# A change to a kernel

A Trainium2 kernel in raw Bass. Each change is traced through the code before it is run; then its result is given, and at the end why.

## The inputs

From the reference program:

~~~python
D_MODEL = 1024
BATCH = 1
SEQ = 1024
DEPTH = 1
DEC_BATCH = 8
DEC_SEQ = 4
PAST_LEN = 2048
PAGE_SIZE = 128
D_MIX = D_MODEL
D_A = D_MIX // 2
N_BLK_A = 8
BLK_W_A = D_A // N_BLK_A
CONV_W = 4
RG_C = 8.0
D_B = D_MIX - D_A
HEAD_DIM = 64
N_HEADS_B = D_B // HEAD_DIM
DILATED_CFG = ((128, 1), (512, 4), (2048, 16))
WIN_MAX = max(w for w, _ in DILATED_CFG)
Q_BLK = 128
ROPE_THETA = 10000.0
N_GROUPS = 4
N_EXP_PER_GROUP = 4
N_EXPERTS = N_GROUPS * N_EXP_PER_GROUP
TOP_K_INNER = 2
D_EXPERT = 512
DN_ALPHA = (2.0 * DEPTH) ** 0.25
DN_BETA = (8.0 * DEPTH) ** -0.25
LN_EPS = 1e-5
NEG_INF = -1e30
kernel_name = "hymba_rglru_dilated_hmoe_step"
F32 = jnp.float32
~~~

The reference program's inputs, by name, type and shape:

~~~text
x_prompt: float32 [1, 1024, 1024]
x_sample: float32 [8, 4, 1024]
state_conv: float32 [8, 3, 512]
state_rglru: float32 [8, 512]
cache_win_k: float32 [8, 2048, 8, 64]
cache_win_v: float32 [8, 2048, 8, 64]
c_prompt: float32 [1, 1024]
c_sample: float32 [8, 1024]
w_ada: float32 [1024, 6144]
b_ada: float32 [6144]
w_in: float32 [1024, 2560]
conv_w: float32 [4, 512]
conv_b: float32 [512]
w_rg_a: float32 [8, 64, 64]
b_rg_a: float32 [8, 64]
w_rg_x: float32 [8, 64, 64]
b_rg_x: float32 [8, 64]
rg_lambda: float32 [512]
g_norm_a: float32 [512]
g_norm_b: float32 [512]
w_out: float32 [1024, 1024]
ln1_g: float32 [1024]
ln1_b: float32 [1024]
w_router_group: float32 [1024, 4]
b_router_group: float32 [4]
w_router_expert: float32 [4, 1024, 4]
b_router_expert: float32 [4, 4]
w_exp_gate: float32 [16, 1024, 512]
w_exp_up: float32 [16, 1024, 512]
w_exp_down: float32 [16, 512, 1024]
ln2_g: float32 [1024]
ln2_b: float32 [1024]
~~~

## The kernel

This version passes the check below. Parts that the changes do not touch are left out, as marked.

~~~python
import math
from contextlib import ExitStack
import numpy as np
import concourse.bass as bass
from concourse import mybir
F32 = mybir.dt.float32
F32R = mybir.dt.float32r
I32 = mybir.dt.int32
ALU = mybir.AluOpType
ACT = mybir.ActivationFunctionType
X = mybir.AxisListType.X
P = 128
D = 1024
KD = D // P
SEQ = 1024
NT = SEQ // P
B = 8
TS = 4
NS = B * TS
TOK = SEQ + NS
DA = 512
CT = DA // P
DB = 512
# ... lines 24 to 26 left out
PAST = 2048
NMOD = 6
NSEQ = 1 + B
MW = 512
QUAD = 4
# ... lines 32 to 44 left out
NEAR = 512
FARM = (PAST - NEAR) // 16
SKEYS = NEAR + TS * FARM + NS
def aligned(offset):
    return (offset + 31) // 32 * 32
def ds(a, n):
    return bass.ds(a, n)
class Sem:
    def __init__(self, sem, unit=1, credit=0):
        self.sem, self.unit, self.credit = sem, unit, credit
    def at(self, events):
        value = (events + self.credit) * self.unit
        assert not isinstance(value, int) or value > 0, "no wait is needed here"
        return value
# ... lines 59 to 71 left out
        self.outer, self.per = self.base + self.n, per
# ... lines 73 to 77 left out
def block_semaphores(nc, ctx):
    taken = []
    def new(name):
        taken.append(nc.alloc_semaphore(name))
# ... lines 82 to 87 left out
def program(nc, a, out, dram):
    ctx = ExitStack()
    with ctx:
        def alloc(c):
            return lambda name, shape, dt=F32: c.enter_context(nc.sbuf_tensor(name, shape, dt))
        sb = alloc(ctx)
# ... lines 94 to 102 stand in the diff
            sbl = alloc(late)
            at_a = aligned(nc.sbuf_base)
            gelu_in = sbl("gelu_in", [P, CT, TOK])
            ssq = sbl("ssq", [P, NT + 1, CT])
            with ExitStack() as c2:
                sb2 = alloc(c2)
                at_q = aligned(nc.sbuf_base)
                qT = sb2("qT", [P, PAIRS, TOK])
                kT = sb2("kT", [P, PAIRS, TOK])
                at_v = aligned(nc.sbuf_base)
                v = sb2("v", [P, NT + 1, DB])
                front(nc, a, out, dram, ident, cols, silu, gelu_in, ssq, qT, kT, v, at_q, at_v, s_cache)
                at_b = aligned(nc.sbuf_base)
# ... lines 116 to 121 stand in the diff
                         for n, at in (("yah", at_q), ("ybh", at_q + 4 * CT * TOK), ("yal", at_a), ("ybl", at_b))}
                sampling(nc, a, ident, qT, kT, v, gelu_in, ybT, ssq, at_v, split, ring0, s_ring0, s_wo)
                mixing(nc, a, out, dram, ident, cols, gelu_in, ybT, ssq, logits, at_v, split, ring0, s_wo, s_rows)
        with ExitStack() as c4:
            sb4 = alloc(c4)
            route = {
                "w": sb4("w12", [P, 2, NT + 1]),
                "slot": sb4("slot_i", [P, 2, NT + 1], I32),
                "expert": sb4("expert_i", [1, SLOT_TILES], I32),
                "end": sb4("end_i", [1, NE], I32),
# ... lines 132 to 137 stand in the diff
                ew = {
                    "gate": sb5("e_wg", [P, KD, FE]),
                    "up": sb5("e_wu", [P, KD, FE]),
                    "down": sb5("e_wd", [P, KF, D]),
                    "s_gate": Sem(new_sem("e_wgate"), 16),
# ... lines 143 to 150 stand in the diff
    RING, RAW = 6, 2
    PIECE = 4 * P * KD
    NSR = B * (CONVW - 1) + B
    NTAIL = B * TS + (CONVW - 1) + 1 + B
# ... lines 155 to 158 left out
    HALF = MW // 2
# ... lines 160 to 166 left out
    with ExitStack() as ctx:
        new_sem = block_semaphores(nc, ctx)
        sb = lambda n, s, dt=F32: ctx.enter_context(nc.sbuf_tensor(n, s, dt))
        ps = lambda n, s: ctx.enter_context(nc.psum_tensor(n, s, F32))
        place = lambda n, s, offset: nc.alloc_sbuf_tensor_at(n, s, F32, offset=offset)
        S = lambda n, unit=1: Sem(new_sem(n), unit)
# ... lines 173 to 202 left out
        rows = place("rows", [40, P], at_wl + 5 * PIECE + 3072)
        mod = place("mod", [P, 2, HALF], at_wl + 3 * PIECE)
        slot = lambda i: at_q + 4 * TOK * i
# ... lines 206 to 215 left out
        s_x = [S(f"n_x{i}", 16) for i in range(4)]
        s_ak = [[S(f"n_a{h}{k}", 16) for k in range(KD)] for h in range(2)]
        s_rows = S("n_rows", 16)
# ... lines 219 to 234 left out
        s_mm = S("n_mm")
# ... lines 236 to 377 left out
        def _(pe):
# ... lines 379 to 387 left out
            def modulate(h, k):
                pe.wait_ge(s_ak[h][k].sem, s_ak[h][k].at(1))
                if h == 1 and k == 0:
                    pe.wait_ge(s_mod.sem, s_mod.at(1))
                for j in range(QUAD):
                    last = nc.tensor.matmul(psQ[QROWS * j:QROWS * (j + 1), 0:HALF], cT[:, k, :], wada[h][k][:, j * HALF:(j + 1) * HALF],
                                            start=(k == 0), stop=(k == KD - 1))
                last.then_inc(s_mm.sem, s_mm.unit)
# ... lines 396 to 706 left out
        def _(v):
# ... lines 708 to 819 left out
            v.wait_ge(s_bias.sem, s_bias.at(QUAD))
            v.wait_ge(s_xe.sem, s_xe.at(NTT))
            v.wait_ge(s_xv.sem, s_xv.at(NTT))
            for h in range(2):
                v.wait_ge(s_mm.sem, s_mm.at(KD * (h + 1)))
                nc.vector.tensor_tensor(mod[:, h, :], psQ[:, 0:HALF], bias[:, h, :], ALU.add).then_inc(s_mod.sem, s_mod.unit)
# ... lines 826 to 879 left out
def attention(nc, a, out, dram, ident, silu, qT, kT, v_all, ybT, ring0, s_ring0):
    FIRST = 2 * D // MW
    GROUPS = (NMOD * D // MW - FIRST) // QUAD
    RING = 4
    STEPS = PAIRS * NT
    PIECES = GROUPS * KD
    assert STEPS == 2 * PIECES
    HALF = 4
    with ExitStack() as ctx:
        new_sem = block_semaphores(nc, ctx)
        sb = lambda n, s, dt=F32: ctx.enter_context(nc.sbuf_tensor(n, s, dt))
        ps = lambda n, s: ctx.enter_context(nc.psum_tensor(n, s, F32))
        S = lambda n, unit=1: Sem(new_sem(n), unit)
# ... lines 893 to 899 left out
        rden = sb("rden", [P, 2, 2])
        psS = ps("a_psS", [P, 2, 2, 512])
# ... lines 902 to 908 stand in the diff
        s_in = S("a_in", 16)
        s_cp = S("a_cp", 16)
        s_cT = S("a_cT")
        s_mw = [S(f"a_mw{p}", 16) for p in range(RING)]
        s_mb = S("a_mb", 16)
        s_mz = S("a_mz")
        s_mm = S("a_mm")
# ... lines 916 to 930 left out
        rows = [divmod(s, NT) for s in range(STEPS)]
        chunks = [(t + HALF) // HALF for _, t in rows]
# ... lines 933 to 935 left out
        cv = a["cache_win_v"].rearrange("b s h d -> b s (h d)")
        ok, ov = (out[n].rearrange("b s h d -> b s (h d)") for n in ("k_s", "v_s"))
        def width(t, c):
            return min(HALF, t + 1 - HALF * c)
        @block.sync
        def _(sp):
# ... lines 942 to 947 stand in the diff
                if n >= RING:
                    sp.wait_ge(s_mm.sem, s_mm.at(n - RING + 1))
                at = (FIRST + QUAD * g) * MW
                sp.dma_start(wring[:, n % RING, :], w_ada[:, k, at:at + QUAD * MW]).then_inc(s_mw[n % RING].sem, s_mw[n % RING].unit)
                if n < GROUPS:
# ... lines 953 to 964 stand in the diff
        @block.gpsimd
        def _(pool):
# ... lines 967 to 971 left out
        def _(pe):
            def scores(s):
                p, t = rows[s]
# ... lines 975 to 995 left out
            def turn_divisor(s):
                pe.wait_ge(s_rb.sem, s_rb.at(s + 1))
                nc.tensor.transpose(psY[:, 1, :], rB[:, s % 2, :, :].rearrange("p h d -> p (h d)"), ident[:, :]).then_inc(s_rt.sem, s_rt.unit)
# ... lines 999 to 1009 left out
            def modulate(n):
                g, k = divmod(n, KD)
                pe.wait_ge(s_mw[n % RING].sem, s_mw[n % RING].at(n // RING + 1))
                if k == 0 and g > 0:
                    pe.wait_ge(s_me.sem, s_me.at(g))
                for j in range(QUAD):
                    last = nc.tensor.matmul(psM[QROWS * j:QROWS * (j + 1), :], cT[:, k, :], wring[:, n % RING, j * MW:(j + 1) * MW],
                                            start=(k == 0), stop=(k == KD - 1))
                last.then_inc(s_mm.sem, s_mm.unit)
            scores(0)
            scores(1)
            pe.wait_ge(s_cT.sem, s_cT.at(2))
# ... lines 1022 to 1029 stand in the diff
                    turn_divisor(s - 1)
                if chunks[s] == 2:
# ... lines 1032 to 1035 left out
        def _(v):
            def mask(s, c):
                p, t = rows[s]
# ... lines 1039 to 1064 left out
            def spread(s):
# ... lines 1066 to 1068 left out
                nc.vector.tensor_copy(rB[:, s % 2, :, :], rden[:, s % 2, :].unsqueeze(2).to_broadcast([P, 2, HD])).then_inc(s_rb.sem, s_rb.unit)
# ... lines 1070 to 1077 left out
            for s in range(STEPS):
# ... lines 1079 to 1084 left out
                    write(s - 1)
                if s + 2 < STEPS and chunks[s + 2] == 2:
# ... lines 1087 to 1094 stand in the diff
            write(STEPS - 1)
        @block.scalar
        def _(act):
            def exponential(s, hh):
                t = rows[s][1]
# ... lines 1100 to 1108 left out
            def copy_even(s, c):
# ... lines 1110 to 1114 left out
                nc.scalar.copy(pT[:, s % 2, 0, HALF * c:HALF * c + m, :], psT[:, 0, 0:m, :]).then_inc(s_tc[0].sem, s_tc[0].unit)
            def divisor(s):
# ... lines 1117 to 1119 left out
                nc.scalar.copy(rD[:, s % 2, :], psY[:, 1, :]).then_inc(s_rc.sem, s_rc.unit)
# ... lines 1121 to 1133 left out
            for g in range(GROUPS):
                act.wait_ge(s_me.sem, s_me.at(g + 1))
                for j in range(QUAD):
                    at = (FIRST + QUAD * g + j) * MW
                    act.dma_start(dram["mod"][:, at:at + MW], mod[QROWS * j:QROWS * j + NSEQ, g, :]).then_inc(s_mo.sem, s_mo.unit)
            act.wait_ge(s_mo.sem, s_mo.at(GROUPS * QUAD))
def sampling(nc, a, ident, qT, kT, v_all, ya, ybT, ssq, at_v, split, ring0, s_ring0, s_wo):
    G = B // 4
    KT_ = 8
    RING = 10
    PIECES = 8 * 2 * G
    NPC = 4 * 2 * G
    NW = 4
    with ExitStack() as ctx:
        new_sem = block_semaphores(nc, ctx)
        sb = lambda n, s, dt=F32: ctx.enter_context(nc.sbuf_tensor(n, s, dt))
# ... lines 1150 to 1156 stand in the diff
        kTs = sb("s_kTs", [P, 2, 4, PAIRS, P])
        qz = sb("s_qz", [P, B, PAIRS, NS])
        kown = sb("s_kown", [P, PAIRS, NS])
        bias = sb("s_bias", [P, SKEYS])
        lg = sb("s_lg", [P, SKEYS])
        pT = sb("s_pT", [P, KT_ + 1, P])
        own = sb("s_own", [P, DB])
        om = sb("s_om", [P, DB])
# ... lines 1165 to 1173 left out
        psS = ps("s_psS", [P, 2, 512])
        psP = ps("s_psP", [P, 4, P])
# ... lines 1176 to 1182 stand in the diff
        s_tp = S("s_tp")
        s_ka = S("s_ka")
# ... lines 1185 to 1187 left out
        s_lg = S("s_slg")
# ... lines 1189 to 1193 left out
        s_r = S("s_r")
# ... lines 1195 to 1212 left out
        near = [P] * 4 + [FARM] * 4
        at = [0, P, 2 * P, 3 * P] + [NEAR + FARM * i for i in range(4)]
# ... lines 1215 to 1221 stand in the diff
            kind, rest = divmod(n, NPC)
            g, h, c = rest // 8, rest // 4 % 2, rest % 4
# ... lines 1224 to 1226 left out
        def rows_of(n):
            kind, rest = divmod(n, NPC)
            return a[("cache_win_k", "cache_win_v")[kind]][4 * (rest // 8) + rest % 4].rearrange("s h d -> s (h d)")
        @block.sync
        def _(sp):
            sp.dma_start(bias[:, :], a["k_sbias"][:, 0, :]).then_inc(s_b.sem, s_b.unit)
            def load(n):
                if n >= RING:
                    s, value = consumed(n - RING)
                    sp.wait_ge(s.sem, s.at(value))
                if n // 4 % 2 == 0:
# ... lines 1238 to 1244 stand in the diff
                if n == 18:
                    sp.wait_ge(s_lg.sem, s_lg.at(1))
# ... lines 1247 to 1263 left out
        def _(pe):
            def turn(u, h):
# ... lines 1266 to 1270 left out
                for cc in range(2):
                    piece = k_piece(g, i // 4, 2 * h + cc)
                    if i % 4 == 0:
                        pe.wait_ge(s_ring[piece % RING].sem, s_ring[piece % RING].at(piece // RING + 1))
# ... lines 1275 to 1277 left out
            def scores(u):
# ... lines 1279 to 1283 left out
                if i == 0 and g >= 1:
                    pe.wait_ge(s_lg.sem, s_lg.at(g))
# ... lines 1286 to 1313 left out
            def values(g, part):
                if part == 0:
                    pe.wait_ge(s_pc.sem, s_pc.at(3 * g + 3))
                    if g >= 1:
                        pe.wait_ge(s_lg.sem, s_lg.at(2))
                for i in range(4) if part == 0 else range(4, KT_ + 1):
                    for c in range(4):
                        if i < KT_:
                            piece = v_piece(g, i // 4, c)
                            if i % 4 == 0:
                                pe.wait_ge(s_ring[piece % RING].sem, s_ring[piece % RING].at(piece // RING + 1))
# ... lines 1325 to 1333 left out
            def select(g):
                pe.wait_ge(s_om.sem, s_om.at(g + 1))
                pe.wait_ge(s_in.sem, s_in.at(2))
                pe.wait_ge(s_lg.sem, s_lg.at(G))
# ... lines 1338 to 1382 left out
        def _(act):
# ... lines 1384 to 1413 left out
            nc.scalar.copy(weights[1][0:FARM, 4:8, :], turn_to[1][1][0:FARM, :, :]).then_inc(s_pc.sem, s_pc.unit)
# ... lines 1415 to 1417 left out
        def _(v):
# ... lines 1419 to 1425 left out
            def mask(g):
# ... lines 1427 to 1430 left out
                nc.vector.tensor_tensor_reduce(
                    out=lg[:, :], in0=psS[:, :, :].rearrange("p a n -> p (a n)")[:, 0:SKEYS], in1=bias[:, :],
                    scale=-0.125, scalar=3e38, op0=ALU.add, op1=ALU.min, accum_out=mn[:, g:g + 1]).then_inc(s_lg.sem, s_lg.unit)
# ... lines 1434 to 1455 left out
            def diagonal(x):
# ... lines 1457 to 1459 left out
                nc.vector.tensor_tensor(dg[:, :, :], ident[:, :].unsqueeze(1).to_broadcast([P, NT, P]),
                                        rab[:, x, :].unsqueeze(2).to_broadcast([P, NT, P]), ALU.mult).then_inc(s_dg.sem, s_dg.unit)
# ... lines 1462 to 1472 left out
            def weigh(g):
                nc.vector.reciprocal(rden[:, g:g + 1], den[:, g:g + 1]).then_inc(s_r.sem, s_r.unit)
                v.wait_ge(s_r.sem, s_r.at(g + 1))
# ... lines 1476 to 1531 left out
def mixing(nc, a, out, dram, ident, cols, ya, ybT, ssq, logits, at_v, split, ring0, s_wo, s_rows):
# ... lines 1533 to 1535 left out
    with ExitStack() as ctx:
        new_sem = block_semaphores(nc, ctx)
        sb = lambda n, s, dt=F32: ctx.enter_context(nc.sbuf_tensor(n, s, dt))
        ps = lambda n, s: ctx.enter_context(nc.psum_tensor(n, s, F32))
        place = lambda n, s, offset, dt=F32: nc.alloc_sbuf_tensor_at(n, s, dt, offset=offset)
        S = lambda n, unit=1: Sem(new_sem(n), unit)
# ... lines 1542 to 1549 stand in the diff
        woh = sb("x_woh", [P, KD, D], F32R)
        u2 = place("x_u2", [P, 2, D], at_v)
        u2T = place("x_u2T", [P, KD, P], at_v + 8 * D)
        zz = place("x_zz", [P, D], at_v + 12 * D)
        lt = place("x_lt", [P, P], at_v + 16 * D)
# ... lines 1555 to 1567 stand in the diff
        dq = place("x_dq", [NS, 2, NS], at_v + 16 * D + 1536)
        half = sb("x_half", [NS, 2])
# ... lines 1570 to 1578 left out
        s_gt = S("x_gt", 16)
        s_cq = S("x_cq", 16)
        s_x = [S(f"x_xt{p}", 16) for p in range(2)]
# ... lines 1582 to 1595 left out
        s_mm = S("x_mm")
# ... lines 1597 to 1614 left out
        s_r = S("x_r")
# ... lines 1616 to 1618 left out
        modrow = dram["mod"]
# ... lines 1620 to 1627 left out
        def _(sp):
# ... lines 1629 to 1631 left out
            def load(t):
                if t >= 2:
                    sp.wait_ge(s_z.sem, s_z.at(t - 1))
                sp.dma_start(xt[0:rows_of(t), t % 2, :], xp[t * P:(t + 1) * P, :] if t < NT else xsm).then_inc(s_x[t % 2].sem, s_x[t % 2].unit)
            def store(t):
                n = rows_of(t)
                sp.wait_ge(s_u2.sem, s_u2.at(t + 1))
                sp.dma_start(dram["u2"][t * P:t * P + n, :], u2[0:n, t % 2, :]).then_inc(s_o2[t % 2].sem, s_o2[t % 2].unit)
# ... lines 1640 to 1643 left out
                sp.dma_start(dram["x1"][t * P:t * P + n, :], x1[0:n, t % 2, :]).then_inc(s_o1[t % 2].sem, s_o1[t % 2].unit)
# ... lines 1645 to 1648 left out
            sp.dma_start(lnb[:, :], a["ln1_b"].rearrange("(o n) -> o n", o=1).to_broadcast([P, D])).then_inc(s_g[1].sem, s_g[1].unit)
            sp.dma_start(mods["sh2"][:, :], prompt_mod("sh2")).then_inc(s_g[2].sem, s_g[2].unit)
            sp.dma_start(lng[:, :], a["ln1_g"].rearrange("(o n) -> o n", o=1).to_broadcast([P, D])).then_inc(s_g[3].sem, s_g[3].unit)
            sp.dma_start(mods["gt1"][:, :], prompt_mod("gt1")).then_inc(s_gt.sem, s_gt.unit)
# ... lines 1653 to 1658 left out
            sp.dma_start(br[:, 0:NG], a["b_router_group"].rearrange("(o n) -> o n", o=1).to_broadcast([P, NG])).then_inc(s_c.sem, s_c.unit)
            sp.dma_start(br[:, NG:], a["b_router_expert"].rearrange("(o g) e -> o (g e)", o=1).to_broadcast([P, NE])).then_inc(s_c.sem, s_c.unit)
            for k, j in names.items():
                for b in range(B):
                    sp.dma_start(modq[k][TS * b:TS * (b + 1), :], modrow[1 + b:2 + b, j * D:(j + 1) * D].to_broadcast([TS, D])).then_inc(s_cq.sem, s_cq.unit)
# ... lines 1664 to 1668 left out
        def _(pool):
            nc.gpsimd.memset(half[:, :], -0.5).then_inc(s_z0.sem, s_z0.unit)
            nc.gpsimd.memset(logits[:, NT, :], 0.0).then_inc(s_z0.sem, s_z0.unit)
# ... lines 1672 to 1679 left out
            for t in range(NT):
# ... lines 1681 to 1684 left out
                nc.gpsimd.tensor_tensor(x1[0:n, par, :], z[0:n, par, :], lng[0:n, :], ALU.mult).then_inc(s_gain.sem, s_gain.unit)
                pool.wait_ge(s_gain.sem, s_gain.at(t + 1))
                nc.gpsimd.tensor_tensor(x1[0:n, par, :], x1[0:n, par, :], lnb[0:n, :], ALU.add).then_inc(s_x1.sem, s_x1.unit)
        @block.vector
        def _(v):
# ... lines 1690 to 1748 left out
            def offset(t):
# ... lines 1750 to 1754 left out
            def modulate(t):
                n, par = rows_of(t), t % 2
                m = mods if t < NT else modq
                v.wait_ge(s_n.sem, s_n.at(t + 1))
                if t >= 2:
                    v.wait_ge(s_o2[par].sem, s_o2[par].at(t // 2))
                    v.wait_ge(s_ut.sem, s_ut.at(t - 1))
                st.link(nc.vector.tensor_tensor(u2[0:n, par, :], z[0:n, par, :], m["sc2"][0:n, :], ALU.mult))
                nc.vector.tensor_tensor(u2[0:n, par, :], u2[0:n, par, :], m["sh2"][0:n, :], ALU.add).then_inc(s_u2.sem, s_u2.unit)
            def route(t):
# ... lines 1765 to 1925 left out
def routing(nc, a, ident, logits, route, ew, new_sem, sb, at_early, psW, psC, psI):
    NTT = NT + 1
    S = lambda n, unit=1, credit=0: Sem(new_sem(n), unit, credit)
    spot = [at_early]
    def early(name, shape, dt=F32):
        at, spot[0] = spot[0], aligned(spot[0] + 4 * math.prod(shape[1:]))
        return nc.alloc_sbuf_tensor_at(name, shape, dt, offset=at)
    table = sb("table", [P, ROUTE])
    at, taken = {}, 0
    for name, wide_ in ROUTE_PARTS:
        at[name] = table[:, taken:taken + wide_]
        taken += wide_
    at_tiles = sum(n for _, n in ROUTE_PARTS[:5])
    ranks, valid, before, iota = at["ranks"], at["valid"], at["before"], at["iota"]
# ... lines 1940 to 1965 left out
    slot = early("slot_f", [P, 2, NTT])
# ... lines 1967 to 1989 left out
    def load(sp):
        sp.dma_start(table[:, :], a["k_route"]).then_inc(s_in.sem, s_in.unit)
        for name in ("gate", "up"):
            sp.dma_start(ew[name][:, :, :], a[f"w_exp_{name}"][0, :, :].rearrange("(k p) f -> p k f", p=P)).then_inc(ew[f"s_{name}"].sem, 16)
    def tokens(pool):
        pool.wait_ge(s_slot.sem, s_slot.at(1))
        for k in range(2):
# ... lines 1997 to 1999 left out
            nc.gpsimd.tensor_tensor(token_at[:, k, :, :], in_tile[:, k, :, :],
                                    tokid.unsqueeze(2).to_broadcast([P, NTT, SLOT_TILES]), ALU.mult).then_inc(s_tok.sem, s_tok.unit)
# ... lines 2002 to 2006 left out
    def sums(pe):
# ... lines 2008 to 2011 left out
        for k in range(2):
            pe.wait_ge(s_row.sem, s_row.at(k + 1))
            pe.wait_ge(s_tok.sem, s_tok.at(k + 1))
            for t in range(NTT):
                rows = P if t < NT else NS
# ... lines 2017 to 2019 left out
    def slots(v):
# ... lines 2021 to 2060 left out
        nc.vector.tensor_tensor(both[:, :, :], both[:, :, :], valid.unsqueeze(2).to_broadcast([P, NTT, NE]), ALU.mult).then_inc(s_m.sem, s_m.unit)
# ... lines 2062 to 2087 left out
        for k in range(2):
            nc.vector.tensor_tensor(row_hot[:, k, :, :], iota.unsqueeze(1).to_broadcast([P, NTT, P]),
                                    row_of[:, k, :].unsqueeze(2).to_broadcast([P, NTT, P]), ALU.is_equal).then_inc(s_row.sem, s_row.unit)
        st.after(nc.vector.tensor_copy(route["slot"][:, :, :], slot[:, :, :]))
# ... lines 2092 to 2095 left out
        st.link(nc.vector.tensor_copy(route["expert"][:, :], ekr[0:1, :]))
        st.link(nc.vector.tensor_copy(route["end"][:, :], end[0:1, :]))
# ... lines 2098 to 2100 left out
        st.link(nc.vector.tensor_copy(route["pairs"][:, :], npair[:, :]))
        v.sem_inc(s_ready.sem, s_ready.unit)
# ... lines 2103 to 2109 stand in the diff
        ps = lambda n, s: ctx.enter_context(nc.psum_tensor(n, s, F32))
        S = lambda n, unit=1, credit=0: Sem(new_sem(n), unit, credit)
        s_pass = new_sem("e_pass")
        s_gu_w, s_d_w = {n: ew[f"s_{n}"] for n in ("gate", "up")}, ew["s_d"]
        H_, L_ = 0, 1
        w = {n: [sb(f"e_{n}{p}", [P, KD, FE], F32R) for p in "hl"] for n in ("gate", "up")}
        at_down = aligned(nc.sbuf_base)
# ... lines 2117 to 2131 left out
        s_x = [S(f"e_x{p}", 16) for p in range(2)]
# ... lines 2133 to 2154 left out
        load_routes, place_tokens, exponentials, sums, slots, s_ready, s_list = routing(
            nc, a, ident, logits, route, ew, new_sem, sb, at_down, tile_expert(psY[:, 0, :]), tile_expert(psY[:, 1, :]), psH[:, 0, 0:SLOT_TILES])
# ... lines 2157 to 2173 left out
        def _(sp):
            def load_gate_up(e):
                for name, split in (("gate", GUC // 2), ("up", GUC)):
                    sp.wait_ge(s_wl.sem, s_wl.at(GUC * (e - 1) + split))
                    sp.dma_start(ew[name][:, :, :], a[f"w_exp_{name}"][ds(e, 1), :, :].rearrange("o (k p) f -> p (o k) f", p=P)).then_inc(s_gu_w[name].sem, s_gu_w[name].unit)
            def load_down(e):
                if not isinstance(e, int) or e >= 1:
# ... lines 2181 to 2189 stand in the diff
            load_down(NE - 1)
            sp.wait_ge(s_ready.sem, s_ready.at(1))
            n = sp.value_load(route["pairs"][0:1, 0:1], min_val=FULL, max_val=PAIRED)
            sp.wait_ge(s_zero.sem, s_zero.at(1))
            with sp.Fori(FULL + 1, PAIRED + 1) as i:
                with sp.If(i > n):
                    for par in range(2):
                        for half in range(2):
                            sp.dma_start(dram["y"][ds((2 * i + par) * P, P), half * 512:(half + 1) * 512], zero[:, :]).then_inc(s_un.sem, s_un.unit)
# ... lines 2199 to 2202 left out
        def _(act):
            def split(e, t, name):
# ... lines 2205 to 2208 left out
                for k in range(0, KD, 2):
                    nc.scalar.copy(w[name][H_][:, k:k + 2, :], ew[name][:, k:k + 2, :]).then_inc(s_wh.sem, s_wh.unit)
            def split_down(e, t):
# ... lines 2212 to 2214 left out
                for k in range(KF):
                    nc.scalar.copy(w["down"][H_][:, k, :], ew["down"][:, k, :]).then_inc(s_dh.sem, s_dh.unit)
            def x_half(t, par, half):
                act.wait_ge(s_t.sem, s_t.at(2 * t + half + 1))
                act.wait_ge(s_up.sem, s_up.at(t - 1))
                nc.scalar.copy(xT[H_][:, par, 4 * half:4 * half + 4, :], psT[:, :, :]).then_inc(s_xh.sem, s_xh.unit)
# ... lines 2221 to 2224 left out
            def hidden(t, par):
                act.wait_ge(s_ht.sem, s_ht.at(t + 1))
                act.wait_ge(s_dn.sem, s_dn.at(2 * (t - 1)))
                nc.scalar.copy(hT[H_][:, par, :, :], psH[:, :, :]).then_inc(s_hh.sem, s_hh.unit)
            def y_half(t, half):
                act.wait_ge(s_dn.sem, s_dn.at(2 * t + half + 1))
                act.wait_ge(s_o[half].sem, s_o[half].at(t))
                nc.scalar.copy(y[:, half, :], psY[:, half, :]).then_inc(s_y.sem, s_y.unit)
                act.wait_ge(s_y.sem, s_y.at(2 * t + half + 1))
                act.dma_start(dram["y"][ds(t * P, P), half * 512:(half + 1) * 512], y[:, half, :]).then_inc(s_o[half].sem, s_o[half].unit)
            def pair(t0):
                for par in range(2):
# ... lines 2237 to 2242 left out
                    x_half(t + 2, par, 0)
                    when_new(act, t + 2, split, "gate")
                    x_half(t + 2, par, 1)
                    when_new(act, t + 2, split, "up")
                    when_new(act, t + 1, split_down)
            exponentials(act)
            split(0, 0, "gate")
# ... lines 2250 to 2261 stand in the diff
            hidden(t, 0)
            gate_tanh(t + 1, 1)
# ... lines 2264 to 2275 left out
        def _(pool):
# ... lines 2277 to 2283 left out
            def fetch(t, par):
                pool.wait_ge(s_t.sem, s_t.at(2 * (t - 1)))
                nc.gpsimd.tensor_copy(ids[:, par:par + 1], route["ids"][:, ds(t, 1)]).then_inc(s_id.sem, s_id.unit)
                pool.wait_ge(s_id.sem, s_id.at(t + 1))
                pool.sem_inc(s_pass, 1)
                nc.gpsimd.indirect_dma_start(
                    out=xg[:, par, :], out_offset=None, in_=dram["u2"],
                    in_offset=bass.IndirectOffsetOnAxis(ap=ids[:, par:par + 1], axis=0)).then_inc(s_x[par].sem, s_x[par].unit)
# ... lines 2292 to 2294 left out
            for rows in s_rows["x1"], s_rows["u2"]:
                pool.wait_ge(rows[0].sem, rows[0].at(NT // 2 + 1))
                pool.wait_ge(rows[1].sem, rows[1].at(NT // 2))
# ... lines 2298 to 2304 left out
        def _(v):
            def rest(e, t, name):
                first = GUC // 2 if name == "up" else 0
                for i in range(GUC // 2):
                    v.wait_ge(s_wh.sem, s_wh.at(GUC * e + first + i + 1))
                    nc.vector.tensor_tensor(w[name][L_][:, 2 * i:2 * i + 2, :], ew[name][:, 2 * i:2 * i + 2, :], w[name][H_][:, 2 * i:2 * i + 2, :],
                                            ALU.subtract).then_inc(s_wl.sem, s_wl.unit)
            def rest_down(e, t):
                for k in range(KF):
                    v.wait_ge(s_dh.sem, s_dh.at(KF * e + k + 1))
                    nc.vector.tensor_tensor(w["down"][L_][:, k, :], ew["down"][:, k, :], w["down"][H_][:, k, :], ALU.subtract).then_inc(s_dl.sem, s_dl.unit)
            def x_half(t, par, half):
                v.wait_ge(s_xh.sem, s_xh.at(2 * t + half + 1))
                blocks = slice(4 * half, 4 * half + 4)
                nc.vector.tensor_tensor(xT[L_][:, par, blocks, :], psT[:, :, :], xT[H_][:, par, blocks, :], ALU.subtract).then_inc(s_tc.sem, s_tc.unit)
# ... lines 2320 to 2332 left out
            def pair(t0):
                for par in range(2):
# ... lines 2335 to 2338 left out
                    x_half(t + 2, par, 0)
                    when_new(v, t + 2, rest, "gate")
                    x_half(t + 2, par, 1)
                    when_new(v, t + 2, rest, "up")
# ... lines 2343 to 2357 stand in the diff
            gated(t + 1, 1)
            hidden(t + 1, 1)
# ... lines 2360 to 2362 left out
        def _(pe):
            def turn(t, par, half):
                pe.wait_ge(s_x[par].sem, s_x[par].at(t // 2 + 1))
# ... lines 2366 to 2387 left out
            def up(t, par):
                e = pe.value_load(route["expert"][0:1, ds(t, 1)], min_val=0, max_val=NE - 1)
                pe.wait_ge(s_h.sem, s_h.at(t - 1))
                gate_or_up(e, t, par, 1, "up").then_inc(s_up.sem, s_up.unit)
# ... lines 2392 to 2407 left out
            def pair(t0):
                for par in range(2):
# ... lines 2410 to 2412 left out
                    up(t + 1, 1 - par)
# ... lines 2414 to 2417 left out
            sums(pe)
            pe.wait_ge(s_ready.sem, s_ready.at(1))
# ... lines 2420 to 2428 stand in the diff
            up(t + 1, 1)
            down(t, 0, 0)
            down(t, 0, 1)
# ... lines 2432 to 2438 stand in the diff
    with ExitStack() as ctx:
        new_sem = block_semaphores(nc, ctx)
# ... lines 2441 to 2450 stand in the diff
        z = sb("f_z", [P, LAG, D])
        zz = sb("f_zz", [P, D])
# ... lines 2453 to 2462 stand in the diff
        s_e = S("f_e")
        s_dg = S("f_dg")
# ... lines 2465 to 2476 left out
        modrow = dram["mod"]
# ... lines 2478 to 2480 left out
        one = lambda i, t: col[0:rows_of(t), i, t:t + 1]
        @block.sync
# ... lines 2483 to 2497 stand in the diff
            sp.wait_ge(s_out.sem, s_out.at(NTT))
            if cached:
                sp.wait_ge(s_cache.sem, s_cache.at(cached))
        @block.gpsimd
        def _(pool):
            for t in range(NTT):
                n = rows_of(t)
                for k in range(2):
# ... lines 2506 to 2512 stand in the diff
                nc.gpsimd.tensor_tensor(x1[0:n, t, :], x1[0:n, t, :], lnb[0:n, :], ALU.add).then_inc(s_o.sem, s_o.unit)
        @block.tensor
# ... lines 2515 to 2526 left out
        def _(v):
            st = Steps(v, s_ch)
            st.link(nc.vector.memset(eps[:, :], EPS))
            v.sem_inc(s_e.sem, s_e.unit)
# ... lines 2531 to 2537 stand in the diff
                v.wait_ge(s_py.sem, s_py.at(t + 1))
                if t == NT:
# ... lines 2540 to 2542 left out
                nc.vector.tensor_tensor(zt, psY[0:n, t % 4, :, :].rearrange("p a n -> p (a n)"), (gt if t < NT else gq)[0:n, :], ALU.mult).then_inc(s_zy.sem, s_zy.unit)
                v.wait_ge(s_zy.sem, s_zy.at(t + 1))
                v.wait_ge(s_x[t].sem, s_x[t].at(1))
                nc.vector.scalar_tensor_tensor(out=zt, in0=x1[0:n, t, :], scalar=ALPHA, in1=zt, op0=ALU.mult, op1=ALU.add,
# ... lines 2547 to 2554 left out
                nc.vector.tensor_tensor(one(NB, t), one(RS, t), one(NM, t), ALU.mult).then_inc(s_nb.sem, s_nb.unit)
# ... lines 2556 to 2562 stand in the diff
                if t >= 1:
                    scales(t - 1)
# ... lines 2565 to 2570 left out
        def _(act):
            for b in range(B):
                act.dma_start(gq[TS * b:TS * (b + 1), :], modrow[1 + b:2 + b, J * D:(J + 1) * D].to_broadcast([TS, D])).then_inc(s_gq.sem, s_gq.unit)
# ... lines 2574 to 2589 left out
def constants():
# ... lines 2591 to 2610 left out
    far = np.concatenate([16 * np.arange(FARM) + i for i in range(TS)])
    cached = np.concatenate([near, far])
# ... lines 2613 to 2644 left out
_SCRATCH = [("mod", (1 + B, NMOD * D)), ("x1", (TOK, D)), ("u2", (TOK, D)),
            ("y", (SLOT_TILES * P, D)), ("k_new", (NS, DB)), ("v_new", (NS, DB))]
def kernel(**inputs):
# ... lines 2648 to 2654 left out
    dram = {n: nc.dram_tensor(f"scratch_{n}", s, F32, kind="Internal").ap() for n, s in _SCRATCH}
# ... lines 2656 to 2658 left out
~~~

## The check

Each version is built for the chip and then run in the instruction-level simulator with its race detector on. The run must end, and the outputs must be finite and agree with the reference within bounds. A version can fail by a data race, a semaphore race, a deadlock, NaN or inf, wrong values, a read of memory that it has not written, or a refusal by the build. The simulator fills memory that was never written with NaN and refuses most reads of bytes that still belong to an earlier tile.

## Change 1, to the kernel above

~~~diff
--- before.py
+++ after.py
@@ -94,9 +94,10 @@
         ident = sb("ident", [P, P])
         cols = sb("cols", [P, 40])
         silu = sb("silu", [P, KD, NSEQ])
-        s_ring0 = [Sem(nc.alloc_semaphore(f"ring{j}"), 16) for j in range(4)]
+        s_ring0 = [Sem(nc.alloc_semaphore(f"ring{j}"), 16) for j in range(8)]
         s_wo = [Sem(nc.alloc_semaphore(f"wo{j}"), 16) for j in range(4)]
         s_rows = {n: [Sem(nc.alloc_semaphore(f"{n}_rows{p}"), 16) for p in range(2)] for n in ("x1", "u2")}
+        s_tables = Sem(nc.alloc_semaphore("tables"), 16)
         s_cache = Sem(nc.alloc_semaphore("cache"), 16)
         logits = sb("logits", [P, NT + 1, NG + NE])
         with ExitStack() as late:
@@ -116,6 +117,7 @@
                 ybT = sb2("ybT", [P, PAIRS, TOK])
                 at_r = aligned(nc.sbuf_base)
                 ring0 = {"at": at_r, "slots": sb2("ring0", [P, 4, 4, DB]),
+                         "at_far": aligned(nc.sbuf_base), "far": sb2("ring_far", [P, 4, 4, DB]),
                          "wo": nc.alloc_sbuf_tensor_at("wo_early", [P, 4, D], F32, offset=at_r + 2 * 16 * DB)}
                 attention(nc, a, out, dram, ident, silu, qT, kT, v, ybT, ring0, s_ring0)
                 split = {n: nc.alloc_sbuf_tensor_at(n, [P, CT, TOK], F32R, offset=at)
@@ -132,6 +134,7 @@
                 "pairs": sb4("pairs_i", [1, 1], I32),
                 "ids": sb4("ids", [P, SLOT_TILES], I32),
             }
+            tables = [sb4(n, [P, D]) for n in ("f_gt", "f_lng", "f_lnb")]
             with ExitStack() as c5:
                 sb5 = alloc(c5)
                 new_sem = block_semaphores(nc, c5)
@@ -143,8 +146,8 @@
                     "s_up": Sem(new_sem("e_wup"), 16),
                     "s_d": Sem(new_sem("e_wdn"), 16),
                 }
-                experts(nc, a, out, dram, ident, logits, route, ew, s_rows)
-            finish(nc, a, out, dram, ident, route, s_cache, 12)
+                experts(nc, a, out, dram, ident, logits, route, ew, s_rows, tables, s_tables)
+            finish(nc, a, out, dram, ident, route, tables, s_tables, s_cache, 12)
 def front(nc, a, out, dram, ident, cols, silu, ga, ssq, qT, kT, v_all, at_q, at_v, s_cache):
     CV, CB, BA, BX, LM = 0, 16, 20, 24, 28
     CH = TOK // 3
@@ -902,7 +905,8 @@
         psT = ps("a_psT", [P, 2, HALF, P])
         psY = ps("a_psY", [P, 2, P])
         psM = ps("a_psM", [P, MW])
-        wring = sb("a_wring", [P, RING, QUAD * MW])
+        assert RING * QUAD * MW <= 16 * DB
+        wring = nc.alloc_sbuf_tensor_at("a_wring", [P, RING, QUAD * MW], F32, offset=ring0["at_far"])
         mbias = sb("a_mbias", [P, GROUPS, MW])
         mod = sb("a_mod", [P, GROUPS, MW])
         cT = sb("a_cT", [P, KD, QROWS])
@@ -942,6 +946,8 @@
             sp.dma_start(bias[:, :], a["k_bias"]).then_inc(s_in.sem, s_in.unit)
             w_ada = a["w_ada"].rearrange("(k p) n -> p k n", p=P)
             b_ada = a["b_ada"].rearrange("(o n) -> o n", o=1)
+            def copy(b):
+                sp.dma_start(ov[b:b + 1, 0:PAST - TS, :], cv[b:b + 1, TS:PAST, :]).then_inc(s_cp.sem, s_cp.unit)
             sp.wait_ge(s_mz.sem, s_mz.at(1))
             for n in range(PIECES):
                 g, k = divmod(n, KD)
@@ -953,12 +959,17 @@
                     for j in range(QUAD):
                         at = (FIRST + QUAD * n + j) * MW
                         sp.dma_start(mbias[QROWS * j:QROWS * j + NSEQ, n, :], b_ada[:, at:at + MW].to_broadcast([NSEQ, MW])).then_inc(s_mb.sem, s_mb.unit)
-                if n % 4 == 3:
-                    b = CT + n // 4
-                    sp.dma_start(ov[b:b + 1, 0:PAST - TS, :], cv[b:b + 1, TS:PAST, :]).then_inc(s_cp.sem, s_cp.unit)
             for c in range(4):
                 rows = a["cache_win_k"][c].rearrange("s h d -> s (h d)")[PAST - NEAR:PAST, :]
                 sp.dma_start(ring0["slots"][:, c, :, :], rows.rearrange("(p i) n -> p i n", i=4)).then_inc(s_ring0[c].sem, s_ring0[c].unit)
+            copy(CT)
+            copy(CT + 1)
+            sp.wait_ge(s_mm.sem, s_mm.at(PIECES))
+            for c in range(4):
+                rows = a["cache_win_k"][c].rearrange("s h d -> s (h d)")[0:PAST - NEAR, :]
+                sp.dma_start(ring0["far"][0:FARM, c, :, :], rows.rearrange("(m i) n -> m i n", i=16)[:, 0:4, :]).then_inc(s_ring0[4 + c].sem, s_ring0[4 + c].unit)
+            copy(CT + 2)
+            copy(CT + 3)
             for dst, new in ((ok, "k_new"), (ov, "v_new")):
                 sp.dma_start(dst[:, PAST - TS:PAST, :], dram[new].rearrange("(b t) n -> b t n", t=TS)).then_inc(s_cp.sem, s_cp.unit)
             sp.wait_ge(s_cp.sem, s_cp.at(B - CT + 2))
@@ -1022,8 +1033,8 @@
             for s in range(STEPS):
                 if s + 2 < STEPS:
                     scores(s + 2)
-                if s % 2 == 1:
-                    modulate(s // 2)
+                if 1 <= s <= PIECES:
+                    modulate(s - 1)
                 turn(s, 0)
                 if s > 0:
                     values(s - 1)
@@ -1087,8 +1098,8 @@
                     mask(s + 2, 1)
                 if chunks[s] == 2:
                     copy_odd(s, 1)
-                if s % 16 == 15:
-                    g = s // 16
+                if s in (KD, PIECES):
+                    g = s // KD - 1
                     v.wait_ge(s_mb.sem, s_mb.at(GROUPS * QUAD))
                     v.wait_ge(s_mm.sem, s_mm.at(KD * (g + 1)))
                     nc.vector.tensor_tensor(mod[:, g, :], psM[:, :], mbias[:, g, :], ALU.add).then_inc(s_me.sem, s_me.unit)
@@ -1150,7 +1161,7 @@
         ps = lambda n, s: ctx.enter_context(nc.psum_tensor(n, s, F32))
         place = lambda n, s, offset, dt=F32: nc.alloc_sbuf_tensor_at(n, s, dt, offset=offset)
         S = lambda n, unit=1: Sem(new_sem(n), unit)
-        ring1 = sb("s_ring", [P, RING - 4, 4, DB])
+        ring1 = sb("s_ring", [P, RING - 8, 4, DB])
         wo = ring0["wo"]
         yah, ybh, yal, ybl = (split[n] for n in ("yah", "ybh", "yal", "ybl"))
         sq = place("s_sqb", [P, CT, SEQ], at_v)
@@ -1176,7 +1187,7 @@
         psO = ps("s_psO", [P, DB])
         s_in = S("s_in", 16)
         s_b = S("s_b", 16)
-        s_ring = [*s_ring0, *(S(f"s_r{j}", 16) for j in range(4, RING))]
+        s_ring = [*s_ring0, *(S(f"s_r{j}", 16) for j in range(8, RING))]
         s_z = S("s_z")
         s_q = S("s_q")
         s_own = S("s_ownc")
@@ -1215,7 +1226,8 @@
         keys = near + [NS]
         start = at + [SKEYS - NS]
         ROUNDS = ((0, 1, 2, 3), (4, 5, 6, 7), (8,))
-        slot = lambda n: ring0["slots"][:, n % RING, :, :] if n % RING < 4 else ring1[:, n % RING - 4, :, :]
+        early = (ring0["slots"], ring0["far"], ring1)
+        slot = lambda n: early[n % RING // 4][:, n % RING % 4, :, :]
         k_piece = lambda g, h, c: 8 * g + 4 * h + c
         v_piece = lambda g, h, c: NPC + 8 * g + 4 * h + c
         def consumed(n):
@@ -1238,7 +1250,7 @@
                     sp.dma_start(slot(n), rows_of(n)[PAST - NEAR:PAST, :].rearrange("(p i) n -> p i n", i=4)).then_inc(s_ring[n % RING].sem, s_ring[n % RING].unit)
                 else:
                     sp.dma_start(slot(n)[0:FARM], rows_of(n)[0:PAST - NEAR, :].rearrange("(m i) n -> m i n", i=16)[:, 0:4, :]).then_inc(s_ring[n % RING].sem, s_ring[n % RING].unit)
-            for n in range(4, PIECES):
+            for n in range(8, PIECES):
                 if n == 8:
                     sp.dma_start(own[:, :], a["k_own"]).then_inc(s_in.sem, s_in.unit)
                     sp.dma_start(sel[:, :, :], a["k_sel"]).then_inc(s_in.sem, s_in.unit)
@@ -1542,8 +1554,8 @@
         at_w = ring0["at"] + 2 * 16 * DB
         xt = place("x_xt", [P, 2, D], ring0["at"])
         z = place("x_z", [P, 2, D], ring0["at"] + 8 * D)
-        assert aligned(nc.sbuf_base) == at_w + 4 * 4 * D
-        rest = sb("x_wo_rest", [P, KD // 2, D])
+        assert ring0["at_far"] == at_w + 4 * 4 * D
+        rest = place("x_wo_rest", [P, KD // 2, D], ring0["at_far"])
         wo = lambda i: ring0["wo"][:, i, :] if i < KD // 2 else rest[:, i - KD // 2, :]
         wol = place("x_wol", [P, KD, D], at_w, F32R)
         yah, ybh, yal, ybl = (split[n] for n in ("yah", "ybh", "yal", "ybl"))
@@ -1555,13 +1567,13 @@
         names = {"gt1": 2, "sh2": 3, "sc2": 4}
         mods = {k: sb(f"x_{k}", [P, D]) for k in names}
         modq = {k: sb(f"xs_{k}", [NS, D]) for k in names}
-        lng = sb("x_lng", [P, D])
-        lnb = sb("x_lnb", [P, D])
+        lng = place("x_lng", [P, D], ring0["at_far"] + 16 * D)
+        lnb = place("x_lnb", [P, D], ring0["at_far"] + 20 * D)
         wr = sb("x_wr", [P, KD, 32])
         br = sb("x_br", [P, NL])
         sel = sb("x_sel", [P, NL])
         one = sb("x_one", [P, 1])
-        x1 = sb("x_x1", [P, 2, D])
+        x1 = place("x_x1", [P, 2, D], ring0["at_far"] + 24 * D)
         ones = place("x_ones", [NS, P], at_v + 16 * D + 512)
         sqs = place("x_sqs", [P, CT, NS], at_v + 16 * D + 1024)
         rq = sb("x_rq", [NS, 2])
@@ -2103,7 +2115,7 @@
         v.wait_ge(s_it.sem, s_it.at(1))
         nc.vector.tensor_copy(route["ids"][:, :], psI).then_inc(s_list.sem, s_list.unit)
     return load, tokens, exponentials, sums, slots, s_ready, s_list
-def experts(nc, a, out, dram, ident, logits, route, ew, s_rows):
+def experts(nc, a, out, dram, ident, logits, route, ew, s_rows, tables, s_tables):
     with ExitStack() as ctx:
         new_sem = block_semaphores(nc, ctx)
         sb = lambda n, s, dt=F32: ctx.enter_context(nc.sbuf_tensor(n, s, dt))
@@ -2181,9 +2193,13 @@
                     sp.wait_ge(s_dl.sem, s_dl.at(KF * e))
                 sp.dma_start(ew["down"][:, :, :], a["w_exp_down"][ds(e, 1), :, :].rearrange("o (k p) f -> p (o k) f", p=P)).then_inc(s_d_w.sem, s_d_w.unit)
             load_routes(sp)
-            sp.wait_ge(s_x[0].sem, s_x[0].at(1))
             load_down(0)
+            sp.wait_ge(s_x[1].sem, s_x[1].at(1))
             load_gate_up(1)
+            gt, lng, lnb = tables
+            sp.dma_start(gt[:, :], dram["mod"][0:1, (NMOD - 1) * D:NMOD * D].to_broadcast([P, D])).then_inc(s_tables.sem, s_tables.unit)
+            sp.dma_start(lng[:, :], a["ln2_g"].rearrange("(o n) -> o n", o=1).to_broadcast([P, D])).then_inc(s_tables.sem, s_tables.unit)
+            sp.dma_start(lnb[:, :], a["ln2_b"].rearrange("(o n) -> o n", o=1).to_broadcast([P, D])).then_inc(s_tables.sem, s_tables.unit)
             with sp.Fori(2, NE) as e:
                 load_gate_up(e)
                 load_down(e - 1)
@@ -2250,12 +2266,12 @@
             split(0, 0, "up")
             x_half(0, 0, 0)
             x_half(0, 0, 1)
+            x_half(1, 1, 0)
+            x_half(1, 1, 1)
             split_down(0, 0)
             act.wait_ge(s_ready.sem, s_ready.at(1))
             gate_tanh(0, 0)
             when_new(act, 1, split, "gate")
-            x_half(1, 1, 0)
-            x_half(1, 1, 1)
             when_new(act, 1, split, "up")
             pair(0)
             t = each_pair(act, pair, 1)
@@ -2343,15 +2359,15 @@
                     when_new(v, t + 1, rest_down)
             slots(v)
             rest(0, 0, "gate")
+            rest(0, 0, "up")
             x_half(0, 0, 0)
             x_half(0, 0, 1)
-            rest(0, 0, "up")
+            x_half(1, 1, 0)
+            x_half(1, 1, 1)
             rest_down(0, 0)
             gated(0, 0)
             when_new(v, 1, rest, "gate")
             hidden(0, 0)
-            x_half(1, 1, 0)
-            x_half(1, 1, 1)
             when_new(v, 1, rest, "up")
             t = each_pair(v, pair)
             hidden_rest(t, 0)
@@ -2420,9 +2436,9 @@
             turn(0, 0, 0)
             turn(0, 0, 1)
             gate(0, 0)
-            up(0, 0)
             turn(1, 1, 0)
             turn(1, 1, 1)
+            up(0, 0)
             t = each_pair(pe, pair)
             gate(t + 1, 1)
             turn_hidden(t)
@@ -2432,7 +2448,7 @@
             turn_hidden(t + 1)
             down(t + 1, 1, 0)
             down(t + 1, 1, 1)
-def finish(nc, a, out, dram, ident, route, s_cache=None, cached=0):
+def finish(nc, a, out, dram, ident, route, tables, s_tables, s_cache=None, cached=0):
     NTT = NT + 1
     J = 5
     LAG = 3
@@ -2441,10 +2457,8 @@
         sb = lambda n, s, dt=F32: ctx.enter_context(nc.sbuf_tensor(n, s, dt))
         ps = lambda n, s: ctx.enter_context(nc.psum_tensor(n, s, F32))
         S = lambda n, unit=1: Sem(new_sem(n), unit)
-        gt = sb("f_gt", [P, D])
+        gt, lng, lnb = tables
         gq = sb("f_gq", [NS, D])
-        lng = sb("f_lng", [P, D])
-        lnb = sb("f_lnb", [P, D])
         y = sb("f_y", [P, 2, NTT, D])
         x1 = sb("f_x1", [P, NTT, D])
         dg = sb("f_dg", [P, 2, NTT, P])
@@ -2453,10 +2467,7 @@
         eps = sb("f_eps", [P, 1])
         col = sb("f_col", [P, 5, NTT])
         psY = ps("f_psY", [P, 4, 2, 512])
-        s_gt = S("f_gt", 16)
         s_gq = S("f_gq", 16)
-        s_lg = S("f_lng", 16)
-        s_lb = S("f_lnb", 16)
         s_y = [S(f"f_y{t}", 16) for t in range(NTT)]
         s_x = [S(f"f_x{t}", 16) for t in range(NTT)]
         s_ch = new_sem("f_ch")
@@ -2483,15 +2494,11 @@
         def _(sp):
             yp = out["y_p"].rearrange("o s d -> (o s) d")
             ys = out["y_s"].rearrange("b t d -> (b t) d")
-            sp.dma_start(gt[:, :], modrow[0:1, J * D:(J + 1) * D].to_broadcast([P, D])).then_inc(s_gt.sem, s_gt.unit)
             for t in range(NTT):
                 n = rows_of(t)
                 if t >= 2:
                     sp.wait_ge(s_y[t - 2].sem, s_y[t - 2].at(2))
                 sp.dma_start(x1[0:n, t, :], dram["x1"][t * P:t * P + n, :]).then_inc(s_x[t].sem, s_x[t].unit)
-                if t == 0:
-                    sp.dma_start(lng[:, :], a["ln2_g"].rearrange("(o n) -> o n", o=1).to_broadcast([P, D])).then_inc(s_lg.sem, s_lg.unit)
-                    sp.dma_start(lnb[:, :], a["ln2_b"].rearrange("(o n) -> o n", o=1).to_broadcast([P, D])).then_inc(s_lb.sem, s_lb.unit)
             for t in range(NTT):
                 sp.wait_ge(s_o.sem, s_o.at(t + 1))
                 sp.dma_start(yp[t * P:(t + 1) * P, :] if t < NT else ys, x1[0:rows_of(t), t, :]).then_inc(s_out.sem, s_out.unit)
@@ -2506,7 +2513,7 @@
                     nc.gpsimd.indirect_dma_start(
                         out=y[0:n, k, t, :], out_offset=None, in_=dram["y"],
                         in_offset=bass.IndirectOffsetOnAxis(ap=route["slot"][0:n, k, t:t + 1], axis=0)).then_inc(s_y[t].sem, s_y[t].unit)
-            pool.wait_ge(s_lb.sem, s_lb.at(1))
+            pool.wait_ge(s_tables.sem, s_tables.at(3))
             for t in range(NTT):
                 n = rows_of(t)
                 pool.wait_ge(s_g.sem, s_g.at(t + 1))
@@ -2531,7 +2538,7 @@
             for k in range(2):
                 nc.vector.tensor_tensor(dg[:, k, :, :], ident[:, :].unsqueeze(1).to_broadcast([P, NTT, P]),
                                         route["w"][:, k, :].unsqueeze(2).to_broadcast([P, NTT, P]), ALU.mult).then_inc(s_dg.sem, s_dg.unit)
-            v.wait_ge(s_gt.sem, s_gt.at(1))
+            v.wait_ge(s_tables.sem, s_tables.at(3))
             def combine(t):
                 n = rows_of(t)
                 zt = z[0:n, t % LAG, :]
@@ -2556,7 +2563,6 @@
             def gain(t):
                 n = rows_of(t)
                 v.wait_ge(s_n.sem, s_n.at(t + 1))
-                v.wait_ge(s_lg.sem, s_lg.at(1))
                 nc.vector.tensor_tensor(x1[0:n, t, :], z[0:n, t % LAG, :], lng[0:n, :], ALU.mult).then_inc(s_g.sem, s_g.unit)
             for t in range(NTT):
                 combine(t)
~~~

### Trace

1. Hunks in order.
- `program`: `s_ring0` goes from 4 to 8 semaphores; `s_tables` is new; `ring_far` [P,4,4,DB] (32 KiB) and `at_far` are new; `tables` (3 × 4 KiB) is allocated before the experts; call signatures change.
- Attention: `a_wring` is placed at `at_far`; the `copy(b)` DMAs move; four `far` loads follow `s_mm.at(PIECES)`; `modulate` runs at s=1..16; the vector add runs at s=8 and s=16.
- Sampling: `ring1` shrinks to 2 slots, `slot` has three parts, and loading starts at 8.
- Mixing: `rest`, `lng`, `lnb` and `x1` are placed in the far region.
- Experts: the sync order changes, there are three table DMAs, and the `x_half`, `rest`, `turn` and `up` prologues are reordered.
- Finish: tables are passed in, and waits become `s_tables.at(3)`.

2. Far region layout. `slots` takes 4·4·512·4 = 32768 bytes, so `at_far` = `at_r` + 32768. The dict is evaluated in order, so `at_far` is read after `slots` and before `far`. `wo_early` is at `at_r` + 16384 and is 16384 bytes long, ending exactly at `at_far`. The assertion `RING * QUAD * MW <= 16 * DB` is 8192 <= 8192, true. The mixing assertion compares `at_far` with `at_r` + 16384 + 16384 and holds. `ring0` itself stays live through mixing.

3. Space in the first three phases. Attention drops a 32 KiB allocation and gains `ring_far`. Sampling has 32 + 16 KiB where it had 48 KiB. Mixing moves 16 + 4 + 4 + 8 = 32 KiB into the region. No growth there.

4. Mixing overlaps. `rest` covers far bytes 0..16D, `lng` 16D..20D, `lnb` 20D..24D, `x1` 24D..32D. D is 1024, so the end is 32768, the region's end. `wol` runs from `at_w` for 32 KiB, ending at far byte 16D, where `lng` begins. It overlays `wo` and `rest` as before, at the same relative addresses. Disjoint otherwise.

5. Does the early far load hit live `a_wring` bytes? GROUPS = (12-4)/4 = 2 and PIECES = 16. The loads come after `sp.wait_ge(s_mm.sem, s_mm.at(PIECES))`. `modulate(15)` waits for its piece and increments `s_mm` on its last matmul. The Trainium skill's TensorE page says matmuls complete in program order, so 16 means that every ring read is over, and every ring DMA had landed before its read. Ordered.

6. Are the new contents right? For n=4..7, `n // 4 % 2` is 1, so sampling would load the far form: cache K of batch n%4, rows 0:1536, `(m i)` with i=16, first 4, into 0:FARM with FARM=96. The attention code loads exactly that for c=0..3 into `far[0:FARM, c]`. `slot(4)` is `early[1][:, 0]`, `slot(7)` is `early[1][:, 3]`, `slot(8)` is `ring1[:, 0]`, `slot(9)` is `ring1[:, 1]`, and `slot(14)` is `far[:,0]` again. The reader waits on `s_ring[piece % RING]` at `piece // RING + 1` = 1, which is `s_ring0[4..7]`, one DMA each. The second round, n=14, first waits on `consumed(4)`. Closed by the same semaphore objects at the head of `s_ring`, which has 8+2 = 10 entries.

7. Modulation cycle? The PE runs n=0 at s=1, n=7 at s=8, n=8 at s=9, n=15 at s=16. `modulate(8)` waits `s_me.at(1)`. The vector engine adds at the end of its s=8 trip after `s_mm` 8, and PE `modulate(7)` stands before `turn(8,0)`. By its s=8 trip the vector engine has `mask(10,1)`, if any, and `write(7)`: these need PE `scores(10)` (trip 8, before `modulate(7)`), plus `turn_divisor(7)` and `values(7)` (trip 8). Nothing printed needs PE trip 9. For g=1, s=16 gives `16 // 8 - 1` = 1 and `s_mm` 16, reached in PE trip 16. `psM` is overwritten only after `s_me` 1. `s_mb` 8 comes from DMAs issued at n=0,1. No cycle in the printed lines.

8. The `s_cp` count: copies 4,5,6,7 plus two tail copies make 6, equal to `B - CT + 2` = 6. The batches match the removed `CT + n // 4`.

9. Expert sync stream. `load_down(0)` no longer waits for `s_x[0]`. Its destination `ew["down"]` is a c5 tensor, while routing's early tensors begin at `at_down`, taken inside `experts` after the gate and up weights. No overlap. `s_x[1].at(1)` is met by `fetch(1,1)`. That needs routing results, which need `load_routes`, issued earlier. Can another fetch meet that wait first? `fetch(3,1)` waits `s_t.at(4)`, hence `turn(1)`, which itself waited for the full 16. The first increment always precedes the second. `load_gate_up(1)` waits `s_wl` 4 and 8, still given by rest gate then rest up.

10. Reordered prologue by hand. ACT: split gate, split up, `x_half` 0/0, 0/1, 1/0, 1/1, then down. Vector: slots, both rests, the same four halves, `rest_down`, `gated`. PE: turn 0/0, 0/1, gate 0, turn 1/0, 1/1, up 0. Vector `rest` up needs only ACT's split up, which precedes ACT's first half. Gate 0 needs both halves of tile 0, available before PE's turn 1/0. ACT `x_half(1,1,0)` waits `s_t.at(3)`, from turn 1/0, and `s_up.at(0)`, which counts zero completed ups. So it does not need the moved `up(0,0)`. `hidden(0,0)` needs up 0, which comes after turn 1/1; that turn's reuse of `psT` needs vector half 1/0, already ahead of `hidden`. Counter orders of `s_xh`, `s_tc`, `s_wh` and `s_wl` stay 0,1,2,3. The chain moves.

11. Is weight overwriting still guarded? The guards inside `split` are left out, but new weights (`when_new(act, 1, ...)`) still come after `gate_tanh(0, 0)`, and their counters of gate and up matmuls keep meaning. `split_down` only moves later, so routing's early bytes are not overwritten sooner.

12. Tables. `dram["mod"]` columns 5D..6D are J=5; attention waited for all eight `s_mo` writes. Three DMAs bring `s_tables` to 48. In finish, the vector engine waits for 48 before `combine` and `gain`; Pool waits for 48 before adding `lnb`. Waiting for the full total, 48, takes in the full 16 of each of the three DMAs, and the Trainium skill's DMA page says that only the full 16 means all data landed. The tensors live in c4, outside the experts' allocations, so no expert tensor overlaps them. The removed `s_gt`, `s_lg` and `s_lb` waits are all replaced in the printed lines.

13. Space in the expert phase grows by 12 KiB. Printed or implied large tensors: `ew` 48 KiB, split weights 96, `xg` 8, `xT` 16, `hT` 8, `y` 4, `zero` about 2, tables 12: about 194 KiB. The remaining tensors are in left-out lines, so the total cannot be formed against the roughly 208 KiB usable. A residual risk. Persistent semaphores rise by 5; that total is also not printed.

14. Weighing. No printed race, wrong count or cycle remains. The riskiest new access is the far-key DMA over the weight ring, closed by `sp.wait_ge(s_mm.sem, s_mm.at(PIECES))`. The unproved part is expert-phase space. The forecast is a pass.

Verdict before the run: it passes the check (chance of passing: 84 in 100).

### Result

The version failed with a data race.

~~~text
RaceCondition: Single-core race (core 0)
WRITE(e_wd) without proper synchronization with prior op READ(x_u2_6267) that updates u2_rows0 to 80, but this WRITE only waited on u2_rows0 >= 64. Both are SDMA packets (numbered per (queue, engine) ring, over the whole run, in the order their producers registered them): prior is packets on HWDGE queue of SP (qSPDynamicHW) engines 0,1,2,3,4,5,6,7,8,9,10,11,12,13,14,15 (#226 on engine 0); current is packets on HWDGE queue of SP (qSPDynamicHW) engines 0,1,2,3,4,5,6,7,8,9,10,11,12,13,14,15 (#231 on engine 0): the two DMAs spray these bytes over their engines differently (or the simulator does no [cut]
Prior Instruction I-6370 :  SP DMACopy wait:S[x_u2]>=9 out=[dt.float32@scratch_u2_set+1048576:[[1024, 32], [1, 1024]]] in=[dt.float32@x_u2_6267_set:[[2048, 32], [1, 1024]]] queue=qSPDynamicHW mode=Copy oob_is_err=True cce_op=AluOpType.bypass single_packet=False ant_dge_precooked=True  update:S[u2_rows0]+=16
Current Instruction I-7559 :  SP DMACopy out=[dt.float32@e_wd_set:[[4096, 128], [1024, 4], [1, 1024]]] in=[dt.float32@in_w_exp_down_set:[[1024, 128], [131072, 4], [1, 1024]]] queue=qSPDynamicHW mode=Copy oob_is_err=True cce_op=AluOpType.bypass single_packet=False ant_dge_precooked=True  update:S[e_wdn]+=16
~~~

## Trying a fix

The prior read, I-6370, is mixing's last `u2` store (32 rows), taking `u2_rows0` to 80. The write into `e_wd`, I-7559, is ordered only after 64; the message is cut. `tables` adds 12288 bytes below `ew`. From the end of `logits`, `e_wd` now starts near 45600 and `x_u2` at 50848, so they overlap. The change also deleted `sp.wait_ge(s_x[0].sem, s_x[0].at(1))`, through which Pool's row waits ordered `load_down(0)`. The sync engine can wait for both `u2` row counts; waiting on them directly spares that load the wait for the gather. `x1`, now at 143520, is 16000 bytes above `at_down`, where early routing tensors likely reach. Vector and ACT therefore wait for its stores.

~~~diff
--- before.py
+++ after.py
@@ -2194,4 +2194,6 @@
                 sp.dma_start(ew["down"][:, :, :], a["w_exp_down"][ds(e, 1), :, :].rearrange("o (k p) f -> p (o k) f", p=P)).then_inc(s_d_w.sem, s_d_w.unit)
             load_routes(sp)
+            for p in range(2):
+                sp.wait_ge(s_rows["u2"][p].sem, s_rows["u2"][p].at(NT // 2 + 1 - p))
             load_down(0)
             sp.wait_ge(s_x[1].sem, s_x[1].at(1))
@@ -2262,4 +2264,6 @@
                     when_new(act, t + 2, split, "up")
                     when_new(act, t + 1, split_down)
+            for p in range(2):
+                act.wait_ge(s_rows["x1"][p].sem, s_rows["x1"][p].at(NT // 2 + 1 - p))
             exponentials(act)
             split(0, 0, "gate")
@@ -2358,4 +2362,6 @@
                     when_new(v, t + 2, rest, "up")
                     when_new(v, t + 1, rest_down)
+            for p in range(2):
+                v.wait_ge(s_rows["x1"][p].sem, s_rows["x1"][p].at(NT // 2 + 1 - p))
             slots(v)
             rest(0, 0, "gate")
~~~

Nine stores alternate over two semaphores, so the final counts are five and four, 80 and 64, as Pool already waits. All were issued in mixing, so the new waits depend on nothing in `experts` and add no cycle. The `e_wd` load then follows every read of `x_u2`, and vector and ACT follow every read of `x1`. No space or semaphore is added. A left-out Pool write over `x1`, or another shifted tensor, could still race; a pass is likelier. Chance of passing: 77 in 100.

The patched version passed the check.

The run confirms that the race on `e_wd` is gone; the patched version was not run on a chip. The `u2` waits cure it. The message names only `u2_rows0`; the wait on `u2_rows1` was not shown to be needed. The `x1` waits on vector and ACT rest on a guess at left-out lines, were not tested alone, and may be more order than needed. `load_down(0)` still need not wait for the gather, though nothing orders it ahead of the gather. Restoring the `s_x[0]` wait was another place for the `e_wd` order; that was not run.

## Why change 1 failed

The Trainium skill's DMA page gives the rule: nothing orders DMAs across the 16 engines; a wait for the earlier one's full completion count, by the later DMA's own engine or through another engine, puts the later DMA after it there. Within one ring a later write does come after an earlier read. Here the first explanation in the message is that the two DMAs spray these bytes over their engines differently, which fits 32 rows against 128, so a chip could be harmed. Before the change the dropped wait carried Pool's `rows[0].at(NT // 2 + 1)` and `rows[1].at(NT // 2)` to sync, because Pool's fetches, whose calls are left out, come after these waits.

The trace in hindsight. Step 9 went wrong. It saw that "`load_down(0)` no longer waits for `s_x[0]`" and closed with "No overlap", having compared `e_wd` only with routing's early tensors. The previous phase's tensors in the same bytes, and stores still reading them, were not considered. The printed `u2 = place("x_u2", [P, 2, D], at_v)`, the allocation order in `program` and the shapes give the overlap. Pool's `for rows in s_rows["x1"], s_rows["u2"]:` shows that the block boundary was not trusted to finish those stores.

Step 12 made the same omission: "no expert tensor overlaps them" says nothing of mixing's tensors. Its conclusion survives because the table DMAs follow the wait on `s_x[1]`, which comes after Pool's row waits. Step 13 counted the 12 KiB as space only, not as a shift of `ew`: without the tables `e_wd` would end at 49152 plus route tensors, short of `x_u2` unless those exceed about 1696 bytes. Step 14's "No printed race, wrong count or cycle remains" was therefore false, and the far-key DMA was not the riskiest access.

To carry over. When a wait is removed or moved, list everything it ordered, also through other engines, including an earlier phase's DMAs that may still use the bytes touched after it. Recompute the overlaps when the same change shifts an address.
